# Adaptive RMS norm, gated short convolution mixer, residual and final norm

A Trainium2 kernel in Tile, and a series of changes to it. Each change is traced through the code, then its result is given.

The kernel normalises `x`, transposes it into `xs`, and lets `ada_group` turn the conditioning vector into per-channel scale and shift, writing each chunk of `hT` as a high and a low F32R part. `plan()` interleaves these groups with the first sixteen channel tiles of the input projection; `parts` accumulates each segment in PSUM banks and `put` adds it into `acc` tiles, after which `mixed` applies products, Silu and the three-tap convolution. A second loop projects the remaining channel tiles over all of `hT` while `gate_piece` builds the residual gate, and a last loop multiplies `ys` by `w_out`, adds the residual and applies the final norm. Weights come in by DMA from `nc.sync` into `raw`, and `split` makes `hi` on ScalarE and `lo` on VectorE for three TensorE products per term. Tile orders the work through data dependencies and through the slots of each tag, and `tc.add_manual_dep` adds a few ordering edges.

## The reference

~~~python
import jax, jax.numpy as jnp
from jax import lax
import numpy as np
D_MODEL = 2048
BATCH = 1
SEQ = 256
DEPTH = 1
N_MIXERS = 2
EXPAND = 2
BRANCH_WIDTH = EXPAND * D_MODEL
SC_WIDTH = 3
LRU_CONV_WIDTH = 4
LRU_HEAD_DIM = 256
LRU_HEADS = BRANCH_WIDTH // LRU_HEAD_DIM
RGLRU_C = 8.0
N_CONV_LAYERS = (DEPTH + 1) // N_MIXERS
N_LRU_LAYERS = DEPTH // N_MIXERS
EPS = 1e-6
kernel_name = "hybrid_shortconv_rglru_adaln"
def rmsnorm(x, g):
    xf = x.astype(jnp.float32)
    y = xf * lax.rsqrt(jnp.mean(xf * xf, axis=-1, keepdims=True) + EPS)
    return (y * g.astype(jnp.float32)).astype(x.dtype)
def adaln(h, c, w, b):
    mod = jnp.einsum('bd,df->bf', jax.nn.silu(c), w) + b
    shift, scale, gate = jnp.split(mod, 3, axis=-1)
    h = h * (1.0 + scale[:, None, :]) + shift[:, None, :]
    return h, gate
def causal_depthwise_conv(u, w):
    width, e = w.shape
    rhs = w[:, None, :].astype(u.dtype)
    return lax.conv_general_dilated(
        u, rhs, window_strides=(1,), padding=[(width - 1, 0)],
        dimension_numbers=('NWC', 'WIO', 'NWC'), feature_group_count=e)
def short_conv_mixer(h, w_in, conv_w, w_out):
    proj = jnp.einsum('bsd,de->bse', h, w_in)
    b_gate, c_gate, v, g = jnp.split(proj, 4, axis=-1)
    u = causal_depthwise_conv(c_gate * v, conv_w)
    y = b_gate * u * jax.nn.silu(g)
    return jnp.einsum('bse,ed->bsd', y, w_out)
def _linear_recurrence_combine(left, right):
    a_l, b_l = left
    a_r, b_r = right
    return a_l * a_r, a_r * b_l + b_r
def rglru_mixer(h, w_in, conv_w, conv_b, w_a, b_a, w_x, b_x, lam, w_out):
    proj = jnp.einsum('bsd,de->bse', h, w_in)
    v, g = jnp.split(proj, 2, axis=-1)
    v = causal_depthwise_conv(v, conv_w) + conv_b
    bsz, seq, e = v.shape
    n_heads, head_dim = w_a.shape[0], w_a.shape[1]
    vh = v.reshape(bsz, seq, n_heads, head_dim)
    r = jax.nn.sigmoid(jnp.einsum('bshi,hij->bshj', vh, w_a) + b_a).reshape(bsz, seq, e)
    i = jax.nn.sigmoid(jnp.einsum('bshi,hij->bshj', vh, w_x) + b_x).reshape(bsz, seq, e)
    log_a = -RGLRU_C * r.astype(jnp.float32) * jax.nn.softplus(-lam.astype(jnp.float32))
    a = jnp.exp(log_a)
    norm_mult = jnp.sqrt(-jnp.expm1(2.0 * log_a))
    b = norm_mult * (i * v).astype(jnp.float32)
    _, hs = lax.associative_scan(_linear_recurrence_combine, (a, b), axis=1)
    y = hs.astype(h.dtype) * jax.nn.silu(g)
    return jnp.einsum('bse,ed->bsd', y, w_out)
def setup_inputs(seed: int = 0) -> dict:
    key = jax.random.key(seed)
    ks = jax.random.split(key, 24)
    D, E, H, Dh = D_MODEL, BRANCH_WIDTH, LRU_HEADS, LRU_HEAD_DIM
    nA, nB = N_CONV_LAYERS, N_LRU_LAYERS
    f32 = jnp.float32
    n = lambda k, shape, s: jax.random.normal(k, shape, f32) * s
    x = jax.random.normal(ks[0], (BATCH, SEQ, D), f32)
    c = jax.random.normal(ks[1], (BATCH, D), f32)
    norm_g = 1.0 + n(ks[2], (DEPTH, D), 0.02)
    ada_w = n(ks[3], (DEPTH, D, 3 * D), 0.5 * D ** -0.5)
    ada_b = n(ks[4], (DEPTH, 3 * D), 0.02)
    sc_w_in = n(ks[5], (nA, D, 4 * E), D ** -0.5)
    sc_conv_w = n(ks[6], (nA, SC_WIDTH, E), SC_WIDTH ** -0.5)
    sc_w_out = n(ks[7], (nA, E, D), E ** -0.5)
    lru_w_in = n(ks[8], (nB, D, 2 * E), D ** -0.5)
    lru_conv_w = n(ks[9], (nB, LRU_CONV_WIDTH, E), LRU_CONV_WIDTH ** -0.5)
    lru_conv_b = n(ks[10], (nB, E), 0.02)
    lru_w_a = n(ks[11], (nB, H, Dh, Dh), Dh ** -0.5)
    lru_b_a = n(ks[12], (nB, H, Dh), 0.02)
    lru_w_x = n(ks[13], (nB, H, Dh, Dh), Dh ** -0.5)
    lru_b_x = n(ks[14], (nB, H, Dh), 0.02)
    a_pow_c = jax.random.uniform(ks[15], (nB, E), f32, minval=0.9, maxval=0.999)
    a0 = a_pow_c ** (1.0 / RGLRU_C)
    lru_lambda = jnp.log(a0) - jnp.log1p(-a0)
    lru_w_out = n(ks[16], (nB, E, D), E ** -0.5)
    final_g = 1.0 + n(ks[17], (D,), 0.02)
    return {
        "x": x, "c": c, "norm_g": norm_g, "ada_w": ada_w, "ada_b": ada_b,
        "sc_w_in": sc_w_in, "sc_conv_w": sc_conv_w, "sc_w_out": sc_w_out,
        "lru_w_in": lru_w_in, "lru_conv_w": lru_conv_w, "lru_conv_b": lru_conv_b,
        "lru_w_a": lru_w_a, "lru_b_a": lru_b_a, "lru_w_x": lru_w_x, "lru_b_x": lru_b_x,
        "lru_lambda": lru_lambda, "lru_w_out": lru_w_out, "final_g": final_g,
    }
def reference(x, c, norm_g, ada_w, ada_b, sc_w_in, sc_conv_w, sc_w_out,
              lru_w_in, lru_conv_w, lru_conv_b, lru_w_a, lru_b_a, lru_w_x, lru_b_x,
              lru_lambda, lru_w_out, final_g):
    for layer in range(DEPTH):
        j = layer // N_MIXERS
        h = rmsnorm(x, norm_g[layer])
        h, gate = adaln(h, c, ada_w[layer], ada_b[layer])
        if layer % N_MIXERS == 0:
            y = short_conv_mixer(h, sc_w_in[j], sc_conv_w[j], sc_w_out[j])
        else:
            y = rglru_mixer(h, lru_w_in[j], lru_conv_w[j], lru_conv_b[j],
                            lru_w_a[j], lru_b_a[j], lru_w_x[j], lru_b_x[j],
                            lru_lambda[j], lru_w_out[j])
        x = x + gate[:, None, :] * y
    return rmsnorm(x, final_g)
_drawn_inputs = setup_inputs
def setup_inputs(seed=0):
    import zlib
    import numpy as np
    out = dict(_drawn_inputs(seed))
    spreads = {}
    factors = {'norm_g': 5.944, 'ada_b': 2.767, 'final_g': 2.829}
    for name, (base, spread) in spreads.items():
        noise = np.random.default_rng([zlib.crc32(name.encode()), seed]).standard_normal(out[name].shape)
        drawn = base * np.exp(spread * noise) if base else spread * noise
        out[name] = __import__('jax').numpy.asarray(drawn.astype(out[name].dtype))
    for name, factor in factors.items():
        out[name] = (out[name] * factor).astype(out[name].dtype)
    return out
~~~

## The kernel

This version passes the check below.

~~~python
from contextlib import ExitStack
import concourse.bass as bass
import concourse.tile as tile
from concourse import mybir
from concourse._compat import with_exitstack
from concourse.masks import make_identity
F32 = mybir.dt.float32
F32R = mybir.dt.float32r
AF = mybir.ActivationFunctionType
ALU = mybir.AluOpType
P = 128
D = 2048
E = 4096
T = 256
KT = D // P
NCT = E // P
TT = T // P
EPS = 1e-6
CT = 4
NCH = 4
NS = CT * NCH
ADA = [1, 1, 2, 2, 2, 2, 2, 2, 2]
SLOT = 2048
ASLOT = 1024
QUARTERS = (1, 2, 3, 0)
LEAD = 0.5
TLS = True
LAG = 20.0
MM = 1.70
MINSEG = 2
AB = 4
RB = 3
HB = 3
LB = 3
NSLOT = KT // CT + 4 * NCH
def plan():
    mm = MM
    steps, ready = [], []
    parts = [(ch, q) for ch in range(NCH) for q in QUARTERS]
    done = {p: 0 for p in parts}
    load, pe, group = 32.0, 0.0, 0
    def ada():
        nonlocal load, group
        steps.append(("ada", group))
        load += ADA[group] * 32
        ready.extend([load + LAG] * ADA[group])
        group += 1
    def take(p, hi):
        nonlocal load, pe
        n = (hi - done[p]) * CT
        steps.append(("mm", *p, done[p], hi))
        load += n
        pe = max(pe, ready[hi - 1], load + 16 - n) + n * mm
        done[p] = hi
    ada()
    while any(done[p] < KT for p in parts):
        while group < len(ADA) and (load + ADA[group] * 32 < pe + LEAD * 20):
            ada()
        new = [p for p in parts if done[p] == 0]
        now = max(pe, ready[0])
        hi = sum(r <= now for r in ready)
        if new:
            take(new[0], hi)
            continue
        old = [p for p in parts if done[p] < KT]
        p = old[0] if hi == KT else min(old, key=lambda p: done[p])
        if hi - done[p] < MINSEG and hi < KT:
            if group < len(ADA):
                ada()
            pe = max(pe, ready[min(done[p] + MINSEG, len(ready)) - 1])
            hi = sum(r <= pe for r in ready)
        take(p, hi)
    return steps
@with_exitstack
def short_conv_layer(ctx: ExitStack, tc: tile.TileContext, x, c, norm_g, ada_w, ada_b, w_in, conv_w, w_out, final_g, out):
    nc = tc.nc
    PSUM = bass.MemoryType.PSUM
    const = ctx.enter_context(tc.tile_pool(name="const", bufs=1))
    adap = ctx.enter_context(tc.tile_pool(name="adap", bufs=2))
    wpool = ctx.enter_context(tc.tile_pool(name="wpool", bufs=2))
    psum = ctx.enter_context(tc.tile_pool(name="psum", bufs=6, space=PSUM))
    hpool = ctx.enter_context(tc.tile_pool(name="hpool", bufs=1, side="right"))
    slots = ctx.enter_context(tc.tile_pool(name="slots", bufs=NSLOT, side="right"))
    def slot(shape, name, dtype=F32):
        return slots.tile(shape, dtype, tag="slot", name=name)
    def raw_tile(name):
        return wpool.tile([P, SLOT], F32, tag="raw", name=name, bufs=RB)
    after = mybir.DependencyInfo(mybir.DependencyClass.NoSync, mybir.DependencyReason.DATA)
    rows1 = const.tile([80, P], F32, tag="rows1", name="rows1")
    rows2 = const.tile([96, P], F32, tag="rows2", name="rows2")
    nc.sync.dma_start(rows1[0:16, :], c.rearrange("o (k p) -> (o k) p", p=P))
    xt = [raw_tile(f"x{t}") for t in range(TT)]
    for t in range(TT):
        for dh in range(2):
            dd = slice(dh * (D // 2), (dh + 1) * (D // 2))
            nc.sync.dma_start(xt[t][:, dd], x[t * P : (t + 1) * P, dd])
    nc.sync.dma_start(rows1[16:32, :], norm_g.rearrange("o (k p) -> (o k) p", p=P))
    nc.sync.dma_start(rows1[32:80, :], ada_b.rearrange("o (k p) -> (o k) p", p=P))
    ident = const.tile([P, P], F32, tag="ident", name="ident")
    make_identity(nc, ident)
    ones = const.tile([P, P], F32, tag="ones", name="ones")
    nc.vector.memset(ones, 1.0)
    eps_t = const.tile([P, 1], F32, tag="eps", name="eps_t")
    nc.vector.memset(eps_t, EPS)
    vec = const.tile([P, 80], F32, tag="vec", name="vec")
    cw = const.tile([P, 96], F32, tag="cw", name="cw")
    silu_c = const.tile([P, KT], F32, tag="silu", name="silu_c")
    def turn(rows, n, lo, dst):
        tp = psum.tile([P, 512], F32, tag="sm", name="tp_v", bufs=2)
        nc.tensor.transpose(tp[:, : n - lo], rows[lo:n, :], ident[lo:n, lo:n])
        nc.vector.tensor_copy(dst, tp[:, : n - lo])
    turn(rows1, 16, 0, vec[:, 0:16])
    silu = nc.scalar.activation(silu_c, vec[:, 0:16], AF.Silu)
    warm = const.tile([P, 1], F32, tag="warm", name="warm")
    root = nc.scalar.activation(warm, eps_t, AF.Sqrt)
    tc.add_manual_dep(root.ins, silu.ins.name, after, reason="one change of table")
    ssq = const.tile([P, 2, TT], F32, tag="ssq", name="ssq")
    rstd = const.tile([P, TT], F32, tag="rstd", name="rstd")
    junk = hpool.tile([P, SLOT], F32, tag="big", name="junk")
    for t in range(TT):
        for dh in range(2):
            dd = slice(dh * (D // 2), (dh + 1) * (D // 2))
            sq = nc.scalar.activation(junk[:, dd], xt[t][:, dd], AF.Square, accum_out=ssq[:, dh, t : t + 1])
            tc.add_manual_dep(sq.ins, root.ins.name, after, reason="one change of table")
    nc.vector.tensor_tensor(out=rstd, in0=ssq[:, 0, :], in1=ssq[:, 1, :], op=ALU.add)
    nc.scalar.activation(rstd, rstd, AF.Sqrt, bias=eps_t, scale=1.0 / D)
    nc.vector.reciprocal(rstd, rstd)
    for dh in range(2):
        dd = slice(dh * (D // 2), (dh + 1) * (D // 2))
        for t in range(TT):
            if t == 0:
                nc.scalar.activation(xt[t][:, dd], xt[t][:, dd], AF.Copy, scale=rstd[:, t : t + 1])
            else:
                nc.vector.tensor_scalar_mul(xt[t][:, dd], xt[t][:, dd], rstd[:, t : t + 1])
    hT = hpool.tile([P, KT, 2 * T], F32R, tag="big", name="hT")
    hh_ = hT[:, :, 0:T]
    hl_ = hT[:, :, T : 2 * T]
    xs = [slot([P, CT, T], f"xs{j}") for j in range(KT // CT)]
    for k in range(0, KT, 2):
        tp = psum.tile([P, 2, T], F32, tag="sm", name="tp_x", bufs=2)
        for i in range(2):
            for t in range(TT):
                nc.tensor.transpose(tp[:, i, t * P : (t + 1) * P], xt[t][:, (k + i) * P : (k + i + 1) * P], ident)
        nc.scalar.copy(xs[k // CT][:, k % CT : k % CT + 2, :], tp)
    turn(rows1, 80, 0, vec)
    gT = vec[:, 16:32]
    b_shift = vec[:, 32:48]
    b_scale = vec[:, 48:64]
    nc.sync.dma_start(rows2[:, :], conv_w.rearrange("w (k p) -> (w k) p", p=P))
    turn(rows2, 96, 0, cw)
    shift = const.tile([P, KT], F32, tag="shift", name="shift")
    scale = const.tile([P, KT], F32, tag="scale", name="scale")
    def split(raw, n):
        hi = wpool.tile([P, SLOT], F32R, tag="hi", name="hi", bufs=HB)
        lo = wpool.tile([P, SLOT], F32R, tag="lo", name="lo", bufs=LB)
        nc.scalar.copy(hi[:, :n], raw[:, :n])
        nc.vector.tensor_tensor(out=lo[:, :n], in0=raw[:, :n], in1=hi[:, :n].bitcast(F32), op=ALU.subtract)
        return hi, lo
    def conv(ct, u, cv):
        nc.scalar.activation(u, cv, AF.Copy, scale=cw[:, 64 + ct : 65 + ct])
        nc.vector.scalar_tensor_tensor(
            out=u[:, 1:T], in0=cv[:, 0 : T - 1], scalar=cw[:, 32 + ct : 33 + ct], in1=u[:, 1:T], op0=ALU.mult, op1=ALU.add
        )
        nc.vector.scalar_tensor_tensor(
            out=u[:, 2:T], in0=cv[:, 0 : T - 2], scalar=cw[:, ct : ct + 1], in1=u[:, 2:T], op0=ALU.mult, op1=ALU.add
        )
    def split_y(dst, y):
        nc.scalar.copy(dst[:, :, 0, :], y)
        nc.vector.tensor_tensor(out=dst[:, :, 1, :], in0=y, in1=dst[:, :, 0, :].bitcast(F32), op=ALU.subtract)
    acc = {}
    gjunk = const.tile([P, P], F32, tag="gjunk", name="gjunk")
    adas = ada_w[0].rearrange("(k p) (s f) -> p k s f", p=P, s=3)
    def ada_group(k0, nk):
        w = nk * P
        gv = adap.tile([P, 2, 2 * P], F32, tag="gv", name="gv")
        turns = [gv[:, :, i * w : (i + 1) * w] for i in range(2 if k0 == 0 and nk == 1 else 1)]
        kk = ASLOT // (2 * w)
        for j in range(0, KT, kk):
            if k0 == 0:
                at = wpool.tile([P, SLOT], F32, tag=("lo", "hi")[j // kk % 2], name="at0", bufs=HB)[:, :ASLOT]
            else:
                at = adap.tile([P, ASLOT], F32, tag="at", name="at", bufs=AB)
            at4 = at.rearrange("p (k s f) -> p k s f", k=kk, s=2)
            for s in range(2):
                nc.sync.dma_start(at4[:, :, s, :], adas[:, j : j + kk, s, k0 * P : k0 * P + w])
            for i in range(kk):
                c_k = silu_c[:, j + i : j + i + 1]
                g2 = turns[(j + i) % len(turns)]
                if j + i < len(turns):
                    nc.vector.tensor_scalar_mul(g2, at4[:, i], c_k)
                else:
                    nc.vector.scalar_tensor_tensor(out=g2, in0=at4[:, i], scalar=c_k, in1=g2, op0=ALU.mult, op1=ALU.add)
        if len(turns) == 2:
            nc.vector.tensor_tensor(out=turns[0], in0=turns[0], in1=turns[1], op=ALU.add)
        tp = psum.tile([P, 4, P], F32, tag="sm", name="tp_g", bufs=2)
        gs = const.tile([P, 4], F32, tag="gs", name="gs", bufs=2)
        for o in range(2 * nk):
            nc.tensor.transpose(tp[:, o, :], gv[:, o // nk, (o % nk) * P : (o % nk + 1) * P], ident)
        for o in range(2 * nk):
            nc.scalar.activation(gjunk, tp[:, o, :], AF.Copy, accum_out=gs[:, o : o + 1])
        ks = slice(k0, k0 + nk)
        nc.vector.tensor_tensor(out=scale[:, ks], in0=gs[:, nk : 2 * nk], in1=b_scale[:, ks], op=ALU.add)
        nc.vector.tensor_tensor(out=shift[:, ks], in0=gs[:, 0:nk], in1=b_shift[:, ks], op=ALU.add)
        nc.vector.scalar_tensor_tensor(
            out=scale[:, ks], in0=scale[:, ks], scalar=1.0, in1=gT[:, ks], op0=ALU.add, op1=ALU.mult
        )
        for k in range(k0, k0 + nk):
            hf = xs[k // CT][:, k % CT, :]
            nc.vector.tensor_scalar(
                out=hf, in0=hf, scalar1=scale[:, k : k + 1], scalar2=shift[:, k : k + 1], op0=ALU.mult, op1=ALU.add
            )
            nc.scalar.copy(hh_[:, k], hf)
            nc.vector.tensor_tensor(out=hl_[:, k], in0=hf, in1=hh_[:, k].bitcast(F32), op=ALU.subtract)
    def parts(ch, qs, k0, k1):
        n_ct = CT
        step = SLOT // (n_ct * P * len(qs))
        assert len(qs) == 1 or k1 - k0 <= step
        banks = {}
        for s0 in range(k0, k1, step):
            sk = min(step, k1 - s0)
            n1 = sk * n_ct * P
            n = n1 * len(qs)
            raw = raw_tile("raw_s")
            for j, q in enumerate(qs):
                col = q * E + ch * CT * P
                nc.sync.dma_start(
                    raw[:, j * n1 : (j + 1) * n1].rearrange("p (k f) -> p k f", k=sk),
                    w_in[0, s0 * P : (s0 + sk) * P, col : col + n_ct * P].rearrange("(k p) f -> p k f", p=P),
                )
            hi, lo = split(raw, n)
            for j, q in enumerate(qs):
                if s0 == k0:
                    banks[q] = [psum.tile([P, 512], F32, tag="mm", name="mm_s") for _ in range(CT // 2)]
                for i in range(sk):
                    k = s0 + i
                    hh, hl = hh_[:, k], hl_[:, k]
                    for m in range(n_ct):
                        o = slice(j * n1 + (i * n_ct + m) * P, j * n1 + (i * n_ct + m + 1) * P)
                        dst = banks[q][m // 2][:, (m % 2) * T : (m % 2 + 1) * T]
                        opens = k == k0 and m % 2 == 0
                        first = nc.tensor.matmul(dst, hi[:, o], hh, start=opens, stop=False, skip_group_check=True)
                        if opens:
                            opener = first
                        elif k == k0:
                            tc.add_manual_dep(first.ins, opener.ins.name, after, reason="the bank's flags are cleared first")
                        nc.tensor.matmul(dst, hi[:, o], hl, start=False, stop=False, skip_group_check=True)
                        nc.tensor.matmul(dst, lo[:, o], hh, start=False, stop=k == k1 - 1, skip_group_check=True)
                if s0 + sk == k1:
                    put(ch, q, k0, banks[q])
    def put(ch, q, k0, banks):
        if k0 == 0:
            acc[ch, q] = slot([P, CT, T], f"acc{ch}{q}")
        for b, bank in enumerate(banks):
            a = acc[ch, q][:, 2 * b : 2 * b + 2, :].rearrange("p a t -> p (a t)")
            if k0 == 0:
                nc.scalar.copy(a, bank)
            else:
                nc.vector.tensor_tensor(out=a, in0=bank, in1=a, op=ALU.add)
    ys = []
    def mixed(ch):
        for h in range(0, CT, 2):
            cq, vq, gq, bq = (acc[ch, q][:, h : h + 2, :] for q in QUARTERS)
            nc.vector.tensor_tensor(out=cq, in0=cq, in1=vq, op=ALU.mult)
            nc.scalar.activation(gq, gq, AF.Silu)
            for j in range(2):
                conv(ch * CT + h + j, vq[:, j, :], cq[:, j, :])
            nc.vector.tensor_tensor(out=gq, in0=gq, in1=bq, op=ALU.mult)
            nc.vector.tensor_tensor(out=vq, in0=vq, in1=gq, op=ALU.mult)
            ys.append(slot([P, 2, 2, T], f"y{len(ys)}", F32R))
            split_y(ys[-1], vq)
    whole = [0] * NCH
    todo = plan()
    while todo:
        step = todo.pop(0)
        if step[0] == "ada":
            g = step[1]
            ada_group(sum(ADA[:g]), ADA[g])
        else:
            _, ch, q, k0, k1 = step
            qs = [q]
            while todo and todo[0][:2] + todo[0][3:] == ("mm", ch, k0, k1) and (len(qs) + 1) * (k1 - k0) * CT * P <= SLOT:
                qs.append(todo.pop(0)[2])
            parts(ch, qs, k0, k1)
            if k1 == KT:
                whole[ch] += len(qs)
                if whole[ch] == 4:
                    mixed(ch)
    ys.extend(slot([P, 2, 2, T], f"y{j}", F32R) for j in range(len(ys), NCT // 2))
    gates = [slot([P, 2, 512], f"gate{j}") for j in range(2)]
    zs = [slot([P, 2, 2, T], f"z{j}") for j in range(2)]
    for j in range(2):
        nc.sync.dma_start(
            gates[j].rearrange("p a f -> p (a f)"),
            ada_b[0:1, 2 * D + j * 1024 : 2 * D + (j + 1) * 1024].partition_broadcast(P),
        )
    def gate(dc):
        return gates[dc // 2][:, dc % 2, :]
    gate_todo = [(dc, j) for dc in range(4) for j in range(0, KT, 2)]
    gacc = [None]
    def gate_piece():
        if not gate_todo:
            return
        dc, j = gate_todo.pop(0)
        at = adap.tile([P, ASLOT], F32, tag="at", name="at_g", bufs=AB)
        at3 = at.rearrange("p (k f) -> p k f", k=2)
        nc.sync.dma_start(at3, adas[:, j : j + 2, 2, dc * 512 : (dc + 1) * 512])
        if j == 0:
            gacc[0] = adap.tile([P, 512], F32, tag="gv", name="gacc")
        ga = gacc[0]
        for i in range(2):
            s = silu_c[:, j + i : j + i + 1]
            if j + i == 0:
                nc.vector.tensor_scalar_mul(ga, at3[:, i, :], s)
            else:
                nc.vector.scalar_tensor_tensor(out=ga, in0=at3[:, i, :], scalar=s, in1=ga, op0=ALU.mult, op1=ALU.add)
        if j + 2 == KT:
            ps = psum.tile([P, 512], F32, tag="sm", name="ps_gate", bufs=2)
            nc.tensor.matmul(ps, ones, ga, start=True, stop=True)
            nc.vector.tensor_tensor(out=gate(dc), in0=ps, in1=gate(dc), op=ALU.add)
    KP = 8
    n_piece = 0
    for ct in range(NS, NCT, 2):
        for q in QUARTERS:
            banks = [psum.tile([P, 2, T], F32, tag="mm", name="mm_b") for _ in range(2)]
            col = q * E + ct * P
            for kp in range(0, KT, KP):
                raw = raw_tile("raw")
                nc.sync.dma_start(
                    raw.rearrange("p (k f) -> p k f", k=KP),
                    w_in[0, kp * P : (kp + KP) * P, col : col + 2 * P].rearrange("(k p) f -> p k f", p=P),
                )
                hi, lo = split(raw, SLOT)
                for m in range(2):
                    for i in range(KP):
                        k = kp + i
                        o = slice((i * 2 + m) * P, (i * 2 + m + 1) * P)
                        nc.tensor.matmul(
                            banks[m].rearrange("p a t -> p (a t)"), hi[:, o], hT[:, k, :], start=k == 0, stop=False, skip_group_check=True
                        )
                        nc.tensor.matmul(banks[m][:, 0, :], lo[:, o], hh_[:, k], start=False, stop=k == KT - 1, skip_group_check=True)
                n_piece += 1
                if n_piece % 2 == 0:
                    gate_piece()
            z = zs[q // 2][:, q % 2]
            for m in range(2):
                nc.scalar.copy(z[:, m, :], banks[m][:, 1, :])
                nc.vector.tensor_tensor(out=z[:, m, :], in0=banks[m][:, 0, :], in1=z[:, m, :], op=ALU.add)
            if q == 1:
                zc = z
            elif q == 2:
                nc.vector.tensor_tensor(out=zc, in0=z, in1=zc, op=ALU.mult)
                for j in range(2):
                    conv(ct + j, z[:, j, :], zc[:, j, :])
                u = z
            elif q == 3:
                nc.scalar.activation(z, z, AF.Silu)
                nc.vector.tensor_tensor(out=u, in0=u, in1=z, op=ALU.mult)
            else:
                nc.vector.tensor_tensor(out=u, in0=z, in1=u, op=ALU.mult)
                split_y(ys[ct // 2], u)
    while gate_todo:
        gate_piece()
    big = hpool.tile([P, 4, D], F32, tag="big", name="big")
    fg = big[:, 2, :]
    for t in range(TT):
        nc.sync.dma_start(big[:, t, :], x[t * P : (t + 1) * P, :])
    nc.sync.dma_start(fg, final_g.rearrange("(o d) -> o d", o=1).partition_broadcast(P))
    fsq = const.tile([P, TT, 4], F32, tag="fsq", name="fsq")
    EP = 4
    LATE = 3
    def out_mm(po, t, ep, hi, lo):
        for i in range(EP):
            ct = ep * EP + i
            y = ys[ct // 2][:, ct % 2]
            yh = y[:, 0, t * P : (t + 1) * P]
            yl = y[:, 1, t * P : (t + 1) * P]
            o = slice(i * 512, (i + 1) * 512)
            nc.tensor.matmul(po, yh, hi[:, o], start=ct == 0, stop=False)
            nc.tensor.matmul(po, yh, lo[:, o], start=False, stop=False)
            nc.tensor.matmul(po, yl, hi[:, o], start=False, stop=ct == NCT - 1)
    def finish(t):
        fs = const.tile([P, 1], F32, tag="fs", name="fs", bufs=2)
        nc.vector.reduce_sum(fs, fsq[:, t, :], axis=mybir.AxisListType.X)
        nc.scalar.activation(fs, fs, AF.Sqrt, bias=eps_t, scale=1.0 / D)
        nc.vector.reciprocal(fs, fs)
        for dc in range(4):
            dd = slice(dc * 512, (dc + 1) * 512)
            if dc % 3 == 0:
                nc.scalar.activation(big[:, t, dd], big[:, t, dd], AF.Copy, scale=fs)
            else:
                nc.vector.tensor_scalar_mul(big[:, t, dd], big[:, t, dd], fs)
            nc.sync.dma_start(out[t * P : (t + 1) * P, dd], big[:, t, dd])
    for dc in range(4):
        dcs = slice(dc * 512, (dc + 1) * 512)
        po = [psum.tile([P, 512], F32, tag="mm", name="mm_o") for _ in range(TT)]
        n_ep = NCT // EP
        late = []
        for ep in range(n_ep):
            raw = raw_tile("raw_o")
            nc.sync.dma_start(
                raw.rearrange("p (k f) -> p k f", k=EP),
                w_out[0, ep * EP * P : (ep + 1) * EP * P, dcs].rearrange("(k p) f -> p k f", p=P),
            )
            hi, lo = split(raw, SLOT)
            out_mm(po[0], 0, ep, hi, lo)
            if dc == 3 and ep >= n_ep - LATE:
                late.append((ep, hi, lo))
            else:
                out_mm(po[1], 1, ep, hi, lo)
        def gated(t):
            r = big[:, t, dcs]
            pr = big[:, 3, (dc % 2) * 1024 + t * 512 : (dc % 2) * 1024 + (t + 1) * 512]
            nc.vector.tensor_tensor(out=pr, in0=po[t], in1=gate(dc), op=ALU.mult)
            nc.vector.tensor_tensor(out=r, in0=r, in1=pr, op=ALU.add)
            nc.scalar.activation(pr, r, AF.Square, accum_out=fsq[:, t, dc : dc + 1])
            nc.vector.tensor_tensor(out=r, in0=r, in1=fg[:, dcs], op=ALU.mult)
        gated(0)
        if dc == 3:
            finish(0)
        for ep, hi, lo in late:
            out_mm(po[1], 1, ep, hi, lo)
        gated(1)
    finish(1)
_INS = ["x", "c", "norm_g", "ada_w", "ada_b", "sc_w_in", "sc_conv_w", "sc_w_out", "final_g"]
def kernel(**inputs):
    import numpy as _np
    import concourse.bacc as _bacc
    from concourse.bass_utils import run_bass_kernel_spmd as _run
    nc = _bacc.Bacc("TRN2", target_bir_lowering=False, num_devices=1)
    arrays, args = {}, []
    for name in _INS:
        a = _np.ascontiguousarray(inputs[name])
        if name in ("x", "sc_conv_w"):
            a = a.reshape(a.shape[1:])
        arrays[f"in_{name}_dram"] = a
        args.append(nc.dram_tensor(f"in_{name}_dram", a.shape, mybir.dt.from_np(a.dtype), kind="ExternalInput").ap())
    args.append(nc.dram_tensor("out_0_dram", (T, D), F32, kind="ExternalOutput").ap())
    with tile.TileContext(nc, schedule_with_timeline_sim=TLS) as tc:
        short_conv_layer(tc, *args)
    r = _run(nc, [arrays], core_ids=[0])
    return r.results[0]["out_0_dram"].reshape(1, T, D)
~~~

## The check

Each version is built for the chip and then run in the instruction-level simulator with its race detector on. The run must end, and the outputs must be finite and agree with the reference within bounds. A version can fail by a data race (a PSUM bank conflict among them), a semaphore race, a deadlock, NaN or inf, wrong values, a read of memory that it has not written, or a refusal by the build. The simulator fills memory that was never written with NaN and refuses most reads of bytes that still belong to an earlier tile. Tile gives a tile its slot at its first write; tiles of one tag take their slots in the order in which the code first writes them, while other ready work may be reordered; a deadlock over slots is found when the kernel is built.

## Change 1, to the kernel above

~~~diff
--- before.py
+++ after.py
@@ -32,6 +32,7 @@
 RB = 3
 HB = 3
 LB = 3
+MERGE = SLOT
 NSLOT = KT // CT + 4 * NCH
 def plan():
     mm = MM
@@ -278,7 +279,7 @@
         else:
             _, ch, q, k0, k1 = step
             qs = [q]
-            while todo and todo[0][:2] + todo[0][3:] == ("mm", ch, k0, k1) and (len(qs) + 1) * (k1 - k0) * CT * P <= SLOT:
+            while todo and todo[0][:2] + todo[0][3:] == ("mm", ch, k0, k1) and (len(qs) + 1) * (k1 - k0) * CT * P <= MERGE:
                 qs.append(todo.pop(0)[2])
             parts(ch, qs, k0, k1)
             if k1 == KT:
@@ -383,9 +384,9 @@
         nc.vector.reduce_sum(fs, fsq[:, t, :], axis=mybir.AxisListType.X)
         nc.scalar.activation(fs, fs, AF.Sqrt, bias=eps_t, scale=1.0 / D)
         nc.vector.reciprocal(fs, fs)
-        for dc in range(4):
-            dd = slice(dc * 512, (dc + 1) * 512)
-            if dc % 3 == 0:
+        for dh in range(2):
+            dd = slice(dh * 1024, (dh + 1) * 1024)
+            if dh == 0:
                 nc.scalar.activation(big[:, t, dd], big[:, t, dd], AF.Copy, scale=fs)
             else:
                 nc.vector.tensor_scalar_mul(big[:, t, dd], big[:, t, dd], fs)
@@ -435,7 +436,7 @@
         arrays[f"in_{name}_dram"] = a
         args.append(nc.dram_tensor(f"in_{name}_dram", a.shape, mybir.dt.from_np(a.dtype), kind="ExternalInput").ap())
     args.append(nc.dram_tensor("out_0_dram", (T, D), F32, kind="ExternalOutput").ap())
-    with tile.TileContext(nc, schedule_with_timeline_sim=TLS) as tc:
+    with tile.TileContext(nc) as tc:
         short_conv_layer(tc, *args)
     r = _run(nc, [arrays], core_ids=[0])
     return r.results[0]["out_0_dram"].reshape(1, T, D)
~~~

The change scales and stores the output in two halves per row tile instead of four quarters, names the merge bound `MERGE`, and builds `TileContext` without `schedule_with_timeline_sim`. Two things are to be checked: whether the two slices `dd` in `finish` cover all `D` columns after `fs` is final, and whether every slot wait, including those on `late`'s `hi` and `lo`, can be met under the default scheduler.

`finish(t)` reduces `fsq[:, t, :]`, whose four columns are the `accum_out` of `gated(t)` for `dc` 0 to 3. `finish(0)` stands after the fourth `gated(0)` and `finish(1)` after the fourth `gated(1)`, so `fs` depends on all four. The slices 0:1024 and 1024:2048 join without a gap, and each is scaled by one engine before its own DMA reads it.

The scheduler picks among ready instructions, but one tag's tiles are first written in code order. The earliest unscheduled instruction therefore lacks a slot only if code order itself overfills a tag. With `n_ep` = 8 and `LATE` = 3, `late` keeps the pairs of `ep` 5, 6 and 7: three `hi` and three `lo` against `HB` = `LB` = 3. They replace pairs 2, 3 and 4, whose last `out_mm` comes earlier, and `split` is not called again. In tag `slot`, 4 `xs` and 16 `acc` make `NSLOT` = 20; `mixed` starts once the `xs` have had their last use, and each call retires four `acc` for two `ys`. At the end 16 `ys`, 2 `gates` and 2 `zs` again make 20. In the other tags too, each tile's last use stands before the first write of the tile that takes its slot.

Verdict: it passes the check.

Result: the version passed the check.

## Change 2, to the kernel above

~~~diff
--- before.py
+++ after.py
@@ -23,15 +23,15 @@
 SLOT = 2048
 ASLOT = 1024
 QUARTERS = (1, 2, 3, 0)
-LEAD = 0.5
+LEAD = 0.0
 TLS = True
-LAG = 20.0
+LAG = 35.0
 MM = 1.70
 MINSEG = 2
 AB = 4
-RB = 3
-HB = 3
-LB = 3
+RB = 5
+HB = 4
+MERGE = 0
 NSLOT = KT // CT + 4 * NCH
 def plan():
     mm = MM
@@ -84,12 +84,12 @@
     def slot(shape, name, dtype=F32):
         return slots.tile(shape, dtype, tag="slot", name=name)
     def raw_tile(name):
-        return wpool.tile([P, SLOT], F32, tag="raw", name=name, bufs=RB)
+        return wpool.tile([P, SLOT], F32R, tag="raw", name=name, bufs=RB)
     after = mybir.DependencyInfo(mybir.DependencyClass.NoSync, mybir.DependencyReason.DATA)
     rows1 = const.tile([80, P], F32, tag="rows1", name="rows1")
     rows2 = const.tile([96, P], F32, tag="rows2", name="rows2")
     nc.sync.dma_start(rows1[0:16, :], c.rearrange("o (k p) -> (o k) p", p=P))
-    xt = [raw_tile(f"x{t}") for t in range(TT)]
+    xt = [wpool.tile([P, SLOT], F32, tag="raw", name=f"x{t}", bufs=RB) for t in range(TT)]
     for t in range(TT):
         for dh in range(2):
             dd = slice(dh * (D // 2), (dh + 1) * (D // 2))
@@ -152,10 +152,10 @@
     scale = const.tile([P, KT], F32, tag="scale", name="scale")
     def split(raw, n):
         hi = wpool.tile([P, SLOT], F32R, tag="hi", name="hi", bufs=HB)
-        lo = wpool.tile([P, SLOT], F32R, tag="lo", name="lo", bufs=LB)
-        nc.scalar.copy(hi[:, :n], raw[:, :n])
-        nc.vector.tensor_tensor(out=lo[:, :n], in0=raw[:, :n], in1=hi[:, :n].bitcast(F32), op=ALU.subtract)
-        return hi, lo
+        full = raw[:, :n].bitcast(F32)
+        nc.scalar.copy(hi[:, :n], full)
+        nc.vector.tensor_tensor(out=raw[:, :n], in0=full, in1=hi[:, :n].bitcast(F32), op=ALU.subtract)
+        return hi, raw
     def conv(ct, u, cv):
         nc.scalar.activation(u, cv, AF.Copy, scale=cw[:, 64 + ct : 65 + ct])
         nc.vector.scalar_tensor_tensor(
@@ -177,7 +177,7 @@
         kk = ASLOT // (2 * w)
         for j in range(0, KT, kk):
             if k0 == 0:
-                at = wpool.tile([P, SLOT], F32, tag=("lo", "hi")[j // kk % 2], name="at0", bufs=HB)[:, :ASLOT]
+                at = wpool.tile([P, SLOT], F32, tag="hi", name="at0", bufs=HB)[:, :ASLOT]
             else:
                 at = adap.tile([P, ASLOT], F32, tag="at", name="at", bufs=AB)
             at4 = at.rearrange("p (k s f) -> p k s f", k=kk, s=2)
@@ -225,7 +225,7 @@
                 col = q * E + ch * CT * P
                 nc.sync.dma_start(
                     raw[:, j * n1 : (j + 1) * n1].rearrange("p (k f) -> p k f", k=sk),
-                    w_in[0, s0 * P : (s0 + sk) * P, col : col + n_ct * P].rearrange("(k p) f -> p k f", p=P),
+                    w_in[0, s0 * P : (s0 + sk) * P, col : col + n_ct * P].bitcast(F32R).rearrange("(k p) f -> p k f", p=P),
                 )
             hi, lo = split(raw, n)
             for j, q in enumerate(qs):
@@ -278,7 +278,7 @@
         else:
             _, ch, q, k0, k1 = step
             qs = [q]
-            while todo and todo[0][:2] + todo[0][3:] == ("mm", ch, k0, k1) and (len(qs) + 1) * (k1 - k0) * CT * P <= SLOT:
+            while todo and todo[0][:2] + todo[0][3:] == ("mm", ch, k0, k1) and (len(qs) + 1) * (k1 - k0) * CT * P <= MERGE:
                 qs.append(todo.pop(0)[2])
             parts(ch, qs, k0, k1)
             if k1 == KT:
@@ -327,7 +327,7 @@
                 raw = raw_tile("raw")
                 nc.sync.dma_start(
                     raw.rearrange("p (k f) -> p k f", k=KP),
-                    w_in[0, kp * P : (kp + KP) * P, col : col + 2 * P].rearrange("(k p) f -> p k f", p=P),
+                    w_in[0, kp * P : (kp + KP) * P, col : col + 2 * P].bitcast(F32R).rearrange("(k p) f -> p k f", p=P),
                 )
                 hi, lo = split(raw, SLOT)
                 for m in range(2):
@@ -399,7 +399,7 @@
             raw = raw_tile("raw_o")
             nc.sync.dma_start(
                 raw.rearrange("p (k f) -> p k f", k=EP),
-                w_out[0, ep * EP * P : (ep + 1) * EP * P, dcs].rearrange("(k p) f -> p k f", p=P),
+                w_out[0, ep * EP * P : (ep + 1) * EP * P, dcs].bitcast(F32R).rearrange("(k p) f -> p k f", p=P),
             )
             hi, lo = split(raw, SLOT)
             out_mm(po[0], 0, ep, hi, lo)
~~~

The change makes `raw` an `F32R` tile loaded from bitcast weights, writes the low part over it in `split`, changes pool depths and plan constants, and disables merging. Two things are to be checked: whether `split` finishes every read of the original `raw` values before overwriting them, and whether a DMA issued from `nc.sync` may have an `F32R` destination.

In `split`, ScalarE reads `full`, the F32 view of `raw`, and writes `hi`. The VectorE subtract reads `full` and `hi` and writes `raw` over the same columns. Reading `hi` makes the subtract wait for the copy, so the other reader of the original values has finished. Within the subtract, input and output are the same elements in the same order, and `tensor_tensor` has no mode that streams two halves of one tensor at once. The overwrite is in order.

`raw_tile` now gives a `[P, SLOT]` tile of type `F32R`, and the weight source carries `.bitcast(F32R)`. The Trainium skill's page "DMA: Bandwidth & Descriptors" says that a float32r source is read as float32, so a float32r destination always counts as a cast, and that casting belongs to DMAs issued from GpSimd. Equal types on both sides do not exempt it. The loads of `rows1`, `xt` and `at0` are plain F32. The first `mm` step of `plan()` enters `parts`, whose `nc.sync.dma_start` into `raw_s` asks the hardware path for that cast. The build stops at this line, before the same pattern in `raw` and `raw_o`.

Verdict: the build refuses it.

Result: the version was refused by the build.

~~~text
ValueError: only gpsimd can initiate dmas that cast (dtypes that differ, or float32r to float32r), but attempted to cast in_=AP(tensor=DRamTensorHandle(name='in_sc_w_in_dram', shape=VecI64([1, 2048, 16384]), dtype=dt.float32r, base_partition=0, manual_sbuf_range=None, manual_base_name=None, donated_from=None), offset=4096, ap=[[16384, 128], [2097152, 1], [1, 512]], const_val=None, runtime_checks=(), dep_tracking_offset=None) to out=AP(tensor=Tile(name='raw_s_221', shape=VecI64([128, 2048]), dtype=dt.float32r, base_partition=0, manual_sbuf_range=None, manual_base_name=None, donated_from=None), offset=0, ap=[[2048, 128], [512, 1], [1, 512]], const_val=None, runtime_checks=(), dep_tracking_offset=None)
  line 439, in kernel: short_conv_layer(tc, *args)
  line 283, in short_conv_layer: parts(ch, qs, k0, k1)
[cut]
~~~

## Change 3, to the kernel above

~~~diff
--- before.py
+++ after.py
@@ -23,15 +23,16 @@
 SLOT = 2048
 ASLOT = 1024
 QUARTERS = (1, 2, 3, 0)
-LEAD = 0.5
+LEAD = 0.0
 TLS = True
-LAG = 20.0
+LAG = 35.0
 MM = 1.70
 MINSEG = 2
 AB = 4
 RB = 3
 HB = 3
 LB = 3
+MERGE = 0
 NSLOT = KT // CT + 4 * NCH
 def plan():
     mm = MM
@@ -43,7 +44,7 @@
         nonlocal load, group
         steps.append(("ada", group))
         load += ADA[group] * 32
-        ready.extend([load + LAG] * ADA[group])
+        ready.extend([load + 20.0] * ADA[group])
         group += 1
     def take(p, hi):
         nonlocal load, pe
@@ -57,6 +58,7 @@
         while group < len(ADA) and (load + ADA[group] * 32 < pe + LEAD * 20):
             ada()
         new = [p for p in parts if done[p] == 0]
+        old = sorted((p for p in parts if 0 < done[p] < KT), key=lambda p: (p[0], done[p]))
         now = max(pe, ready[0])
         hi = sum(r <= now for r in ready)
         if new:
@@ -136,13 +138,13 @@
     hh_ = hT[:, :, 0:T]
     hl_ = hT[:, :, T : 2 * T]
     xs = [slot([P, CT, T], f"xs{j}") for j in range(KT // CT)]
+    turn(rows1, 80, 0, vec)
     for k in range(0, KT, 2):
         tp = psum.tile([P, 2, T], F32, tag="sm", name="tp_x", bufs=2)
         for i in range(2):
             for t in range(TT):
                 nc.tensor.transpose(tp[:, i, t * P : (t + 1) * P], xt[t][:, (k + i) * P : (k + i + 1) * P], ident)
         nc.scalar.copy(xs[k // CT][:, k % CT : k % CT + 2, :], tp)
-    turn(rows1, 80, 0, vec)
     gT = vec[:, 16:32]
     b_shift = vec[:, 32:48]
     b_scale = vec[:, 48:64]
@@ -190,27 +192,28 @@
                     nc.vector.tensor_scalar_mul(g2, at4[:, i], c_k)
                 else:
                     nc.vector.scalar_tensor_tensor(out=g2, in0=at4[:, i], scalar=c_k, in1=g2, op0=ALU.mult, op1=ALU.add)
-        if len(turns) == 2:
-            nc.vector.tensor_tensor(out=turns[0], in0=turns[0], in1=turns[1], op=ALU.add)
-        tp = psum.tile([P, 4, P], F32, tag="sm", name="tp_g", bufs=2)
-        gs = const.tile([P, 4], F32, tag="gs", name="gs", bufs=2)
-        for o in range(2 * nk):
-            nc.tensor.transpose(tp[:, o, :], gv[:, o // nk, (o % nk) * P : (o % nk + 1) * P], ident)
-        for o in range(2 * nk):
-            nc.scalar.activation(gjunk, tp[:, o, :], AF.Copy, accum_out=gs[:, o : o + 1])
-        ks = slice(k0, k0 + nk)
-        nc.vector.tensor_tensor(out=scale[:, ks], in0=gs[:, nk : 2 * nk], in1=b_scale[:, ks], op=ALU.add)
-        nc.vector.tensor_tensor(out=shift[:, ks], in0=gs[:, 0:nk], in1=b_shift[:, ks], op=ALU.add)
-        nc.vector.scalar_tensor_tensor(
-            out=scale[:, ks], in0=scale[:, ks], scalar=1.0, in1=gT[:, ks], op0=ALU.add, op1=ALU.mult
-        )
-        for k in range(k0, k0 + nk):
-            hf = xs[k // CT][:, k % CT, :]
-            nc.vector.tensor_scalar(
-                out=hf, in0=hf, scalar1=scale[:, k : k + 1], scalar2=shift[:, k : k + 1], op0=ALU.mult, op1=ALU.add
+        with tc.high_priority():
+            if len(turns) == 2:
+                nc.vector.tensor_tensor(out=turns[0], in0=turns[0], in1=turns[1], op=ALU.add)
+            tp = psum.tile([P, 4, P], F32, tag="sm", name="tp_g", bufs=2)
+            gs = const.tile([P, 4], F32, tag="gs", name="gs", bufs=2)
+            for o in range(2 * nk):
+                nc.tensor.transpose(tp[:, o, :], gv[:, o // nk, (o % nk) * P : (o % nk + 1) * P], ident)
+            for o in range(2 * nk):
+                nc.scalar.activation(gjunk, tp[:, o, :], AF.Copy, accum_out=gs[:, o : o + 1])
+            ks = slice(k0, k0 + nk)
+            nc.vector.tensor_tensor(out=scale[:, ks], in0=gs[:, nk : 2 * nk], in1=b_scale[:, ks], op=ALU.add)
+            nc.vector.tensor_tensor(out=shift[:, ks], in0=gs[:, 0:nk], in1=b_shift[:, ks], op=ALU.add)
+            nc.vector.scalar_tensor_tensor(
+                out=scale[:, ks], in0=scale[:, ks], scalar=1.0, in1=gT[:, ks], op0=ALU.add, op1=ALU.mult
             )
-            nc.scalar.copy(hh_[:, k], hf)
-            nc.vector.tensor_tensor(out=hl_[:, k], in0=hf, in1=hh_[:, k].bitcast(F32), op=ALU.subtract)
+            for k in range(k0, k0 + nk):
+                hf = xs[k // CT][:, k % CT, :]
+                nc.vector.tensor_scalar(
+                    out=hf, in0=hf, scalar1=scale[:, k : k + 1], scalar2=shift[:, k : k + 1], op0=ALU.mult, op1=ALU.add
+                )
+                nc.scalar.copy(hh_[:, k], hf)
+                nc.vector.tensor_tensor(out=hl_[:, k], in0=hf, in1=hh_[:, k].bitcast(F32), op=ALU.subtract)
     def parts(ch, qs, k0, k1):
         n_ct = CT
         step = SLOT // (n_ct * P * len(qs))
@@ -278,7 +281,7 @@
         else:
             _, ch, q, k0, k1 = step
             qs = [q]
-            while todo and todo[0][:2] + todo[0][3:] == ("mm", ch, k0, k1) and (len(qs) + 1) * (k1 - k0) * CT * P <= SLOT:
+            while todo and todo[0][:2] + todo[0][3:] == ("mm", ch, k0, k1) and (len(qs) + 1) * (k1 - k0) * CT * P <= MERGE:
                 qs.append(todo.pop(0)[2])
             parts(ch, qs, k0, k1)
             if k1 == KT:
~~~

The change moves `turn(rows1, 80, 0, vec)` ahead of the `xs` transposes, puts the end of `ada_group` under `tc.high_priority()`, changes plan constants, and disables merging. Two things are to be checked: whether the raised instructions can take their `sm` and `gs` slots in code order without a deadlock, and whether every segment from `plan()` reads only `hT` chunks that earlier `ada` steps wrote.

Tag `sm` has two slots, and in code order its tiles up to the last group are two `tp_v`, eight `tp_x`, the `tp_v` for `cw`, then one `tp_g` per group. Each one's readers, a copy to `vec`, `xs` or `cw`, or the `accum_out` activations, come before the tile two places later. Tag `gs` also has two slots; group g waits for the two adds of group g − 2, which are earlier too. Priority only ranks ready instructions, and first writes within a tag keep code order, so each wait points backwards and no circle closes. The moved `turn` reads only `rows1` and `ident`, and still writes all 80 columns of `vec` before `ada_group` reads them.

In `plan()`, `ada()` appends the step and extends `ready` together. Every `hi` is a count over `ready`, so it never exceeds the chunks whose step was already emitted, whatever `LEAD` or the added 20.0 are. When a segment of a part already begun would be short and `hi` is below `KT`, `ada()` runs first if groups remain, and `hi` is counted again after `pe` is raised, leaving at least one chunk. `MERGE` = 0 keeps `qs` at one entry, so `step` is 4 and the loop over `s0` covers `k0` to `k1`.

Verdict: it passes the check.

Result: the version passed the check.
